# A change to a kernel

A Trainium2 kernel in raw Bass. Each change is traced through the code before it is run; then its result is given, and at the end why.

## The inputs

From the reference program:

~~~python
D_MODEL = 1024
BATCH = 1
SEQ = 512
DEPTH = 1
HEAD_DIM = 64
DIL_CONFIGS = ((128, 1), (512, 4), (2048, 16))
N_DIL_GROUPS = 3
DIL_HEADS = 4
DIL_WIDTH = DIL_HEADS * HEAD_DIM
MOBA_HEADS = 8
MOBA_WIDTH = MOBA_HEADS * HEAD_DIM
MOBA_BLOCK = 256
MOBA_TOPK = 3
MOBA_QCHUNK = 16
RMS_EPS = 1e-6
NEG_INF = -1e30
SPLIT_SIZES = (N_DIL_GROUPS * 3 * DIL_WIDTH, DIL_WIDTH, 3 * MOBA_WIDTH, MOBA_WIDTH, D_MODEL, D_MODEL)
IN_COLS = N_DIL_GROUPS * 3 * DIL_WIDTH + DIL_WIDTH + 4 * MOBA_WIDTH + 2 * D_MODEL
kernel_name = 'hybrid_dilated_moba_gated'
_drawn_inputs = setup_inputs
def setup_inputs(seed: int = 0) -> dict:
    key = jax.random.key(seed)
    ks = jax.random.split(key, 8)
    x = jax.random.normal(ks[0], (BATCH, SEQ, D_MODEL), jnp.float32)
    norm_g = 1.0 + 0.05 * jax.random.normal(ks[1], (DEPTH, D_MODEL), jnp.float32)
    w_in = jax.random.normal(ks[2], (DEPTH, D_MODEL, IN_COLS), jnp.float32) * D_MODEL ** -0.5
    b_merge = 0.1 * jax.random.normal(ks[3], (DEPTH, 2 * D_MODEL), jnp.float32)
    w_pa = jax.random.normal(ks[4], (DEPTH, DIL_WIDTH, D_MODEL), jnp.float32) * DIL_WIDTH ** -0.5
    w_pb = jax.random.normal(ks[5], (DEPTH, MOBA_WIDTH, D_MODEL), jnp.float32) * MOBA_WIDTH ** -0.5
    w_out = jax.random.normal(ks[6], (DEPTH, D_MODEL, D_MODEL), jnp.float32) * D_MODEL ** -0.5
    final_g = 1.0 + 0.05 * jax.random.normal(ks[7], (D_MODEL,), jnp.float32)
    return {'x': x, 'norm_g': norm_g, 'w_in': w_in, 'b_merge': b_merge,
            'w_pa': w_pa, 'w_pb': w_pb, 'w_out': w_out, 'final_g': final_g}
def setup_inputs(seed=0):
    import zlib
    import numpy as np
    out = dict(_drawn_inputs(seed))
    spreads = {}
    factors = {'norm_g': 3.942, 'b_merge': 8.0}
    for name, (base, spread) in spreads.items():
        noise = np.random.default_rng([zlib.crc32(name.encode()), seed]).standard_normal(out[name].shape)
        drawn = base * np.exp(spread * noise) if base else spread * noise
        out[name] = jnp.asarray(drawn.astype(out[name].dtype))
    for name, factor in factors.items():
        out[name] = (out[name] * factor).astype(out[name].dtype)
    return out
~~~

## The kernel

This version passes the check below. Parts that the changes do not touch are left out, as marked.

~~~python
from contextlib import ExitStack
import concourse.bass as bass
from concourse import mybir
import numpy as np
F32 = mybir.dt.float32
F32R = mybir.dt.float32r
I32 = mybir.dt.int32
ALU = mybir.AluOpType
ACT = mybir.ActivationFunctionType
AX = mybir.AxisListType
P = 128
SEQ = 512
D = 1024
TT = SEQ // P
KT_D = D // P
HD = 64
HU = 4
UW = HU * HD
EPS = 1e-6
# ... lines 20 to 32 left out
C_RB = C_RA + D
# ... lines 34 to 36 left out
CHUNKS = []
for u, kind in enumerate(UNITS):
# ... lines 39 to 44 left out
ND = D // P
# ... lines 46 to 53 left out
NRING = 4
LOAD_OF = {item: n for n, item in enumerate(LOADS)}
def step_kind(n):
    return CHUNKS[n // 2][0]
def unit_step(u, kind, j):
    return 2 * [c[0] for c in CHUNKS[:3 * (u + 1)]].index(kind, 3 * u) + j
def stacks_before(n):
    return 2 * sum(1 for m in range(n) if stacks(m))
def k_stacks_before(n):
    return 2 * sum(1 for m in range(n) if stacks(m) and step_kind(m) == "k")
def pbank(n):
    return n % 2
def stacks(n):
    return n < 6 * NU and step_kind(n) in "kq" and UNITS[n // 6] in STACKED
def last_user(n):
    return max([m for m in range(n) if m % 2 == n % 2 and step_kind(m) != "y"], default=None)
def taken_count(n):
    return sum(1 for m in range(n + 1) if m % 2 == n % 2 and step_kind(m) != "y" and not stacks(m))
def ysteps(n):
    return sum(1 for m in range(n) if step_kind(m) == "y")
# ... lines 74 to 82 left out
        return [(P * i * (i + 1) // 2, P * (i + 1)) for i in range(TT)]
    if kind == BAND:
        return [(P, P), (256, 256), (512, 256), (768, 256)]
    return [(P * i, P) for i in range(TT)]
def pfill(kind, f):
    if kind == FULL:
        return P * f * (f + 1) // 2
    return 512 * f
def blocks(kind):
    out = []
    for i, (at, n) in enumerate(prow(kind)):
        for b in range(n // P):
            kt = b if kind == FULL else (i - n // P + 1 + b if kind == BAND else i)
            out.append((i, kt, at + P * b))
    return out
def minima(kind):
    if kind == FULL:
        return [(i, 1, i) for i in range(TT)]
# ... lines 101 to 106 stand in the diff
_s = _m = _t = 0
for h in range(NH):
    x = Head()
    x.n, x.unit, x.kind = h, h // HU, UNITS[h // HU]
    x.local, x.pair, x.part = h % HU, (h % HU) // 2, HD * (h % 2)
    x.fills, x.rows, x.blocks, x.minima = fills(x.kind), prow(x.kind), blocks(x.kind), minima(x.kind)
    x.s0, x.m0, x.t0 = _s, _m, _t
    x.tfills = -(-len(x.blocks) // 4)
    _s, _m, _t = _s + len(x.fills), _m + len(x.minima), _t + x.tfills
    HEADS.append(x)
def scores_slot(h):
    return 6 * (h // HU + 1) + h % HU
SCORES = {scores_slot(h): h for h in range(NH)}
TURNS = {scores_slot(h) + 1: h for h in range(NH)}
VALUES = {scores_slot(h) + 2: h for h in range(NH)}
MISC = []
COEF = scores_slot(NDIL * HU - 1) + 3
MISC += [(COEF + 2 + 3 * c + g, "a", (c, g)) for c in range(2) for g in range(NDIL)]
# ... lines 125 to 130 left out
def gated_in(slot):
    return [n for n, (w, c) in enumerate(GATED)
            if (GATED_A if w == "a" else GATED_B).get(slot) == c]
def hybrid_layer_program(nc, x, norm_g, w_in, b_merge, w_pa, w_pb, w_out, final_g, out):
    stats_dram = nc.dram_tensor("stats_by_position", (SEQ, NDIL * 8), F32, kind="Internal").ap()
    top = ExitStack()
    with top:
        def sb(name, shape, dt, stack=top):
            return stack.enter_context(nc.sbuf_tensor(name, shape, dt))
        def sem(name):
            return top.enter_context(nc.semaphore(name))
        raw = sb("raw", [P, NRAW, 2048], F32)
        w_hi = sb("w_hi", [P, NRING, 1024], F32R)
        w_lo = sb("w_lo", [P, NRING, 1024], F32R)
        gat_hi = sb("gat_hi", [P, 6, SEQ], F32R)
        gat_lo = sb("gat_lo", [P, 6, SEQ], F32R)
        d_quad = sb("d_quad", [P, P], F32)
        d_hex = sb("d_hex", [P, P], F32)
        ident = sb("ident", [P, P], F32)
# ... lines 150 to 162 stand in the diff
        dstack.close()
        fg = sb("fg", [P, D], F32)
        hstack = ExitStack()
        hT_hi = sb("hT_hi", [P, KT_D, SEQ], F32R, hstack)
        hT_lo = sb("hT_lo", [P, KT_D, SEQ], F32R, hstack)
        xstack = ExitStack()
        xs = sb("xs", [P, TT, D], F32, xstack)
        squares = sb("squares", [P, TT, D], F32, xstack)
        xstack.close()
        astack = ExitStack()
        probs = sb("probs", [P, 2, 1280], F32, astack)
        fstack = ExitStack()
        KTf = sb("KTf", [P, 2, 4 * SEQ], F32, fstack)
        QTf = sb("QTf", [P, 2, 2 * SEQ], F32, fstack)
        fstack.close()
        KTs = sb("KTs", [P, HU, 2, SEQ], F32R, astack)
        QTs = sb("QTs", [P, HU, SEQ], F32R, astack)
        Vs = sb("Vs", [P, 2, TT, UW], F32, astack)
        probsT = sb("probsT", [P, 1280], F32, astack)
        o_dil = sb("o_dil", [P, NDIL, TT, UW], F32, astack)
        o_full = sb("o_full", [P, TT, 2 * UW], F32, astack)
        zf = sb("zf", [P, 6, SEQ], F32, astack)
        dil_T = sb("dil_T", [P, 2, SEQ], F32, astack)
        stats = sb("stats", [P, TT, NDIL * 8], F32, astack)
        stats3 = sb("stats3", [P, NDIL * TT, NDIL, 8], F32, astack)
        gmin = sb("gmin", [P, NDIL * TT, HU], F32, astack)
        gdif = sb("gdif", [P, NDIL * TT, NDIL, HU], F32, astack)
        gexp = sb("gexp", [P, NDIL * TT, NDIL, HU], F32, astack)
        gsum = sb("gsum", [P, NDIL * TT, NDIL, HU], F32, astack)
        gtot = sb("gtot", [P, NDIL * TT, HU], F32, astack)
        grec = sb("grec", [P, NDIL * TT, HU], F32, astack)
        coef = sb("coef", [P, NDIL * TT, HU], F32, astack)
        fmin = sb("fmin", [P, 2 * HU, TT], F32, astack)
        fsum = sb("fsum", [P, 2 * HU, TT], F32, astack)
        frec = sb("frec", [P, 2 * HU, TT], F32, astack)
        astack.close()
        hstack.close()
# ... lines 200 to 206 stand in the diff
        mrg_lo = sb("mrg_lo", [P, ND, SEQ], F32R)
        ysum = sb("ysum", [P, 2, SEQ], F32)
        ps = top.enter_context(nc.psum_tensor("ps", [P, 8, 512], F32))
# ... lines 210 to 216 stand in the diff
        raw_in = [sem(f"raw_in{i}") for i in range(NRAW)]
        first_half_in = [sem(f"first_half_in{i}") for i in range(2)]
        const_step = sem("const_step")
        consts_ready = sem("consts_ready")
        squared = sem("squared")
        act_chain = sem("act_chain")
        dve_chain = sem("dve_chain")
        var_ready = sem("var_ready")
        rstd_ready = sem("rstd_ready")
        x_scaled = sem("x_scaled")
        vecs_turned = sem("vecs_turned")
        gb_ready = sem("gb_ready")
        x_turned = sem("x_turned")
        hT_hi_ready = sem("hT_hi_ready")
        hT_lo_ready = sem("hT_lo_ready")
        hi_ready = sem("hi_ready")
        lo_ready = sem("lo_ready")
# ... lines 234 to 249 left out
        valued = sem("valued")
        values_taken = sem("values_taken")
        stats_out = sem("stats_out")
        stats_in = sem("stats_in")
        gdif_ready = sem("gdif_ready")
        gexp_ready = sem("gexp_ready")
        o_scaled = sem("o_scaled")
        dil_gated = sem("dil_gated")
        gated_hi = sem("gated_hi")
        gated_lo = sem("gated_lo")
        y_taken = sem("y_taken")
        merged = sem("merged")
        mrg_hi_ready = sem("mrg_hi_ready")
        mrg_lo_ready = sem("mrg_lo_ready")
        out_ready = sem("out_ready")
        res_in = [sem(f"res_in{i}") for i in range(2)]
        res_added = sem("res_added")
# ... lines 267 to 273 stand in the diff
        w_pb_t = w_pb.rearrange("(k p) c -> p k c", p=P)
        w_out_t = w_out.rearrange("(k p) c -> p k c", p=P)
        x_t = x.rearrange("b (n p) d -> p (b n) d", p=P)
        out_t = out.rearrange("b (n p) d -> p (b n) d", p=P)
        def raw_waits(item, half=0):
            if item == ("w", 0):
                return first_half_in[half], 16
            n = LOAD_OF[item]
            count = 0
            for m in range(n % NRAW, n + 1, NRAW):
                k, c = LOADS[m]
                count += 0 if m == 0 else 32 if k == "w" and CHUNKS[c][0] == "y" else 16
            return raw_in[n % NRAW], count
        def halves_before(n):
            return (2 * sum(1 for k, _ in LOADS[:n + 1] if k == "w"),
                    2 * sum(1 for k, _ in LOADS[:n + 1] if k == "out"))
        def raw_half(n):
            slot = LOAD_OF[("w", n // 2)] % NRAW
            kt = 6 if step_kind(n) == "y" else KT_D
# ... lines 293 to 295 left out
        def raw_out(k):
            return raw[:, LOAD_OF[("out", k // 2)] % NRAW, D * (k % 2):D * (k % 2) + D]
        def wo(part, k):
            a, b = (wo_a_hi, wo_b_hi) if part == "hi" else (wo_a_lo, wo_b_lo)
            return a[:, k, :] if k < 5 else b[:, k - 5, :]
        def pair_ring(t, n):
            at = n // 2 * 2 % NRING
            return t[:, at:at + 2, :]
# ... lines 304 to 319 left out
        def halves(e):
            return slice(HD * e, HD * e + HD), slice(HD - HD * e, 2 * HD - HD * e)
# ... lines 322 to 325 left out
        def proj_taken_wait(eng, n):
            if stacks(n) and step_kind(n) == "k":
                eng.wait_ge(k_low, k_stacks_before(n) + 2)
            elif stacks(n):
# ... lines 330 to 334 left out
        def _(sp):
            for i in range(TT):
                sp.dma_start(xs[:, i, :], x_t[:, i, :]).then_inc(x_in[i], 16)
            for n, (k, c) in enumerate(LOADS):
                if n >= NRAW:
                    ring_n, out_n = halves_before(n - NRAW)
                    sp.wait_ge(hi_ready, ring_n)
                    sp.wait_ge(lo_ready, ring_n)
                    if out_n:
                        sp.wait_ge(wo_hi_ready, out_n)
                        sp.wait_ge(wo_lo_ready, out_n)
                slot, s = raw[:, n % NRAW, :], raw_in[n % NRAW]
                if k == "out":
                    sp.dma_start(slot.rearrange("p (k c) -> p k c", k=2), w_out_t[:, 2 * c:2 * c + 2, :]).then_inc(s, 16)
                elif CHUNKS[c][0] == "y":
                    at = CHUNKS[c][1]
                    dst = slot[:, 0:6 * 256].rearrange("p (k c) -> p k c", k=6)
                    sp.dma_start(dst[:, 0:2, :], w_pa_t[:, :, at:at + 256]).then_inc(s, 16)
                    sp.dma_start(dst[:, 2:6, :], w_pb_t[:, :, at:at + 256]).then_inc(s, 16)
                else:
                    at = CHUNKS[c][1]
                    dst = slot.rearrange("p (k c) -> p k c", k=KT_D)
                    if n == 0:
                        sp.dma_start(dst[:, :, 0:P], w_in_t[:, :, at:at + P]).then_inc(first_half_in[0], 16)
                        sp.dma_start(dst[:, :, P:256], w_in_t[:, :, at + P:at + 256]).then_inc(first_half_in[1], 16)
                    else:
                        sp.dma_start(dst, w_in_t[:, :, at:at + 256]).then_inc(s, 16)
            sp.wait_ge(masked, _s)
            sp.dma_start(fg[:, :], final_g.partition_broadcast(P)).then_inc(fg_in, 16)
            sp.wait_ge(projected, NS - 2)
# ... lines 365 to 379 stand in the diff
            def link(ins):
                ins.then_inc(const_step, 1)
                steps[0] += 1
                pool.wait_ge(const_step, steps[0])
            link(nc.gpsimd.memset(ident[:], 0.0))
            nc.gpsimd.affine_select(out=ident[:], in_=ident[:], compare_op=ALU.not_equal, fill=1.0, base=0,
                                    pattern=[[-1, P]], channel_multiplier=1).then_inc(consts_ready, 1)
            pool.wait_ge(consts_ready, 1)
            def lows(n):
                pool.wait_ge(hi_ready, n + 1)
                s, count = raw_waits(("w", n // 2), n % 2)
                pool.wait_ge(s, count)
                if n >= NRING:
                    pool.wait_ge(projected, n - 2)
                src, kt = raw_half(n)
                nc.gpsimd.tensor_tensor(ring(w_lo, n, kt), src, ring(w_hi, n, kt).bitcast(F32),
                                        ALU.subtract).then_inc(lo_ready, 1)
            link(nc.gpsimd.iota(d_full[:], [[-1, 512]], base=384, channel_multiplier=1,
                                allow_small_or_imprecise_dtypes=True))
            link(nc.gpsimd.affine_select(out=d_full[:], in_=d_full[:], compare_op=ALU.is_ge, fill=BIG, base=384,
                                         pattern=[[-1, 512]], channel_multiplier=1))
            band = d_band[:].rearrange("p (a c) -> p a c", a=2)
            link(nc.gpsimd.iota(band, [[0, 2], [-1, 256]], base=P, channel_multiplier=1,
                                allow_small_or_imprecise_dtypes=True))
            link(nc.gpsimd.affine_select(out=band, in_=band, compare_op=ALU.is_ge, fill=BIG, base=P,
                                         pattern=[[0, 2], [-1, 256]], channel_multiplier=1))
            link(nc.gpsimd.affine_select(out=band, in_=band, compare_op=ALU.is_ge, fill=BIG, base=0,
                                         pattern=[[0, 2], [1, 256]], channel_multiplier=-1))
            link(nc.gpsimd.iota(d_quad[:], [[-4, P]], base=0, channel_multiplier=4,
                                allow_small_or_imprecise_dtypes=True))
            link(nc.gpsimd.affine_select(out=d_quad[:], in_=d_quad[:], compare_op=ALU.is_ge, fill=BIG, base=0,
# ... lines 411 to 421 left out
        def _(pe):
            pe.wait_ge(consts_ready, 1)
            for _ in range(WARM):
                pe.matmul(ps[:, 0, 0:P], ident[:, :], ident[:, :], start=True, stop=True)
            for i in range(TT):
                pe.wait_ge(x_scaled, i + 1)
                for k in range(KT_D):
                    if i == TT - 1 and k == 7:
                        pe.wait_ge(gb_ready, 1)
                    last = pe.transpose(ps[:, k, P * i:P * i + P], xs[:, i, P * k:P * k + P], ident[:, :])
                last.then_inc(x_turned, 1)
                if i == TT - 2:
                    pe.wait_ge(vec_in, 32)
                    pe.transpose(ps[:, 7, SEQ - 24:SEQ], vecs[:, :], ident[0:24, 0:24]).then_inc(vecs_turned, 1)
# ... lines 436 to 446 left out
            def step_pieces(n):
                kind = step_kind(n)
# ... lines 449 to 463 left out
                def column_tile(k):
# ... lines 465 to 468 left out
                    last = term(ps[:, pbank(n), :], k, KT_D, ring(w_hi, n, KT_D)[:, k, :],
                                ring(w_lo, n, KT_D)[:, k, :], hT_hi[:, k, :], hT_lo[:, k, :],
                                hh_count=k + 1 if n == 0 else 0)
                    if k == KT_D - 1:
                        last.then_inc(projected, 1)
                def value_rows(i, ks):
                    kind_u = UNITS[n // 6]
                    t = 2 * (n % 2) + i
                    for k in ks:
                        hh, hl = (rows_of(kind_u, h[:, k, :], t) for h in (hT_hi, hT_lo))
                        wh, wl = (pair_ring(w, n)[:, :, P * k:P * k + P] for w in (w_hi, w_lo))
                        o = ps[:, pbank(n), UW * i:UW * i + UW].rearrange("p (j c) -> p j c", j=2)
                        pe.matmul(o, hh, wh, start=(k == 0), stop=False)
                        pe.matmul(o, hl, wh, start=False, stop=False)
                        last = pe.matmul(o, hh, wl, start=False, stop=(k == KT_D - 1))
                    if i == 1 and ks[-1] == KT_D - 1:
                        last.then_inc(projected, 1)
                def branches(ks):
                    for k in ks:
                        b = k >= 2
                        last = term(ps[:, ybank(n) + b, :], k - 2 * b, 4 if b else 2, ring(w_hi, n, 6)[:, k, :],
# ... lines 490 to 492 left out
                if kind == "v":
                    pieces = [lambda i=i, k=k: value_rows(i, [k, k + 1]) for i in range(2) for k in range(0, KT_D, 2)]
                elif kind == "y":
                    pieces = [lambda k=k: branches([k, k + 1]) for k in range(0, 6, 2)]
                else:
                    pieces = [lambda k=k: column_tile(k) for k in range(KT_D)]
# ... lines 499 to 501 left out
            def turn_misc(m, what, at):
                if m:
                    pe.wait_ge(misc_taken, m)
                if what == "a":
                    c, g = at
                    pe.wait_ge(o_scaled, g + 1)
                    src = [o_dil[:, g, t, P * c:P * c + P] for t in range(TT)]
                else:
                    pe.wait_ge(values_taken, NDIL * HU + 2 * at + 2)
                    src = [o_full[:, t, P * at:P * at + P] for t in range(TT)]
                for t in range(TT):
                    last = pe.transpose(ps[:, MB, P * t:P * t + P], src[t], ident[:, :])
                last.then_inc(misc_ready, 1)
            def scores(h, f):
# ... lines 516 to 524 left out
                bank = ps[:, SB + (h.s0 + f) % 2, :]
                for i, at, k0, nk in h.fills[f][2]:
                    rows = slice(P * i, P * i + P)
                    if h.kind in STACKED:
                        nk = max(nk, 256)
                        for part in range(2):
                            last = pe.matmul(bank[:, at:at + nk], QTs[:, h.local, rows],
                                             KTs[:, h.local, part, k0:k0 + nk], start=(part == 0), stop=(part == 1))
                    else:
                        K, Q = (t[h.part:h.part + HD, h.pair, 0:SEQ] for t in (KTf, QTf))
                        last = pe.matmul(bank[:, at:at + nk], Q[:, rows], K[:, k0:k0 + nk], start=True, stop=True)
                last.then_inc(scored, 1)
            def turns(h, f):
                for f in [f]:
                    if h.t0 + f >= 2:
                        turn_taken_wait(pe, h.t0 + f - 2)
                    for b, (i, _, at) in enumerate(h.blocks[4 * f:4 * f + 4]):
                        pe.wait_ge(exp_ready, TT * h.n + i + 1)
                        last = pe.transpose(ps[:, TB + (h.t0 + f) % 2, P * b:P * b + P],
                                            probs[:, h.n % 2, at:at + P], ident[:, :])
                    last.then_inc(turned, 1)
            def values(h):
# ... lines 547 to 549 left out
                    pe.wait_ge(values_taken, h.n)
                for j in range(2):
                    proj_taken_wait(pe, unit_step(h.unit, "v", j))
                for i in range(TT):
                    mine = [(b, kt) for b, (q, kt, _) in enumerate(h.blocks) if q == i]
                    for b, kt in mine:
                        last = pe.matmul(ps[:, PVB, HD * i:HD * i + HD], probsT[:, P * b:P * b + P],
                                         Vs[:, h.unit % 2, kt, HD * h.local:HD * h.local + HD],
                                         start=((b, kt) == mine[0]), stop=((b, kt) == mine[-1]))
                last.then_inc(valued, 1)
            for s in range(NS):
                score, turn = [], []
                if s in SCORES:
                    h = HEADS[SCORES[s]]
                    score = [lambda h=h, f=f: scores(h, f) for f in range(len(h.fills))]
                if s in TURNS:
                    h = HEADS[TURNS[s]]
                    turn = [lambda h=h, f=f: turns(h, f) for f in range(h.tfills)]
# ... lines 568 to 577 stand in the diff
                    piece()
# ... lines 579 to 585 stand in the diff
                    proj_taken_wait(pe, NS - 3)
                    proj_taken_wait(pe, NS - 4)
# ... lines 588 to 602 stand in the diff
                    last = pe.matmul(o, ml, wo("hi", k)[:, cols], start=False, stop=(k == KT_D - 1))
                    if k == KT_D - 1:
                        last.then_inc(out_ready, 1)
        @block.scalar
        def _(act):
            def highs(n):
                s, count = raw_waits(("w", n // 2), n % 2)
                act.wait_ge(s, count)
                if n == 2:
                    act.wait_ge(hi_ready, 2)
                if n >= NRING:
                    act.wait_ge(projected, n - 2)
                src, kt = raw_half(n)
                nc.scalar.copy(ring(w_hi, n, kt), src).then_inc(hi_ready, 1)
            def wo_highs(k):
                s, count = raw_waits(("out", k // 2))
                act.wait_ge(s, count)
                if k == 0:
# ... lines 621 to 628 left out
            nc.scalar.activation(unread[:], ident[:, 0:1], ACT.Sqrt)
            for i in range(TT):
                act.wait_ge(x_in[i], 16)
                nc.scalar.activation(squares[:, i, :], xs[:, i, :], ACT.Square,
                                     accum_out=ss[:, i:i + 1]).then_inc(squared, 1)
                act.wait_ge(var_ready, i + 1)
                nc.scalar.activation(rstd[:, i:i + 1], rvar[:, i:i + 1], ACT.Sqrt).then_inc(rstd_ready, 1)
# ... lines 636 to 638 left out
            for k in range(KT_D):
                nc.scalar.activation(hT_hi[:, k, :], ps[:, k, :], ACT.Copy,
                                     scale=gb[:, k:k + 1]).then_inc(hT_hi_ready, 1)
            def take_step(n):
                kind = step_kind(n)
                u, j = n // 6, n % 2
                src = ps[:, pbank(n), :]
                if kind in ("q", "v") or (kind == "k" and UNITS[u] in STACKED):
# ... lines 647 to 649 left out
                    if kind in "kq" and UNITS[u] in STACKED:
                        for e in range(2):
                            same, _ = halves(e)
                            dst = KTs[same, 2 * j + e, 0, :] if kind == "k" else QTs[same, 2 * j + e, :]
                            nc.scalar.activation(dst, src[same, :], ACT.Copy,
                                                 scale=HD ** -0.5 if kind == "q" else 1.0).then_inc(split_hi, 1)
                    elif kind == "q":
                        nc.scalar.activation(residue_major(UNITS[u], QTf[:, j, 0:SEQ]),
                                             residue_order(UNITS[u], src), ACT.Copy,
                                             scale=HD ** -0.5).then_inc(proj_taken[pbank(n)], 1)
# ... lines 660 to 664 left out
                elif kind == "z":
                    act.wait_ge(projected, n + 1)
                    nc.scalar.activation(zf[:, n - NZ0, :], src, ACT.Tanh, scale=0.5).then_inc(z_tanh, 1)
                elif kind in ("ra", "rb"):
# ... lines 669 to 675 left out
                    nc.scalar.activation(gate[:, 2 * b + j, :], src, ACT.Tanh, scale=0.5,
                                         bias=hbias[:, 8 * b + c:8 * b + c + 1]).then_inc(proj_taken[pbank(n)], 1)
            def take_turns(h):
                for f in range(h.tfills):
                    if (h.t0 + f) % 2 == 0:
# ... lines 681 to 684 left out
                        nc.scalar.copy(probsT[:, 512 * f:512 * f + n],
                                       ps[:, TB, 0:n]).then_inc(turn_taken[0], 1)
            def exps(h):
                for i, (at, n) in enumerate(h.rows):
                    k = [a <= i < a + c for a, c, _ in h.minima].index(True)
                    act.wait_ge(min_ready, h.m0 + k + 1)
                    row = probs[:, h.n % 2, at:at + n]
                    nc.scalar.activation(row, row, ACT.Exp, bias=nmin(h, i), scale=-1.0,
                                         accum_out=psum_den(h, i)).then_inc(exp_ready, 1)
            def by_position(g):
                if DIL[g] == 1:
                    return [(stats_dram.rearrange("(n p) c -> p n c", p=P), slice(0, P))]
                return [(stats_dram.rearrange("(p n) c -> p n c", p=P), slice(0, P))]
            n_out = [0]
            def store_stats(g):
                act.wait_ge(exp_ready, TT * HU * (g + 1))
                for view, part in by_position(g):
                    act.dma_start(view[:, :, 8 * g:8 * g + 8], stats[part, :, 8 * g:8 * g + 8]).then_inc(stats_out, 16)
                    n_out[0] += 1
            def load_stats():
                act.wait_ge(stats_out, 16 * n_out[0])
                for g in range(NDIL):
                    for view, part in by_position(g):
                        dst = stats3[part, TT * g:TT * g + TT, :, :].rearrange("p n g c -> p n (g c)")
# ... lines 709 to 713 left out
            for s in range(NS):
# ... lines 715 to 718 left out
                if s and step_kind(s - 1) == "y":
# ... lines 720 to 729 left out
                        if w == "a":
                            act.wait_ge(dil_gated, c + 1)
                        else:
                            act.wait_ge(misc_taken, [m[1:] for m in MISC].index(("b", c)) + 1)
                        t = c if w == "a" else 2 + c
                        nc.scalar.copy(gat_hi[:, t, :], zf[:, t, :]).then_inc(gated_hi, 1)
                if s in SCORES:
                    exps(HEADS[SCORES[s]])
                if s in TURNS:
                    take_turns(HEADS[TURNS[s]])
                for g in range(NDIL):
                    if s == scores_slot(HU * g + 3) + 1:
                        store_stats(g)
                if s == COEF - 1:
                    load_stats()
                if s == COEF:
                    act.wait_ge(gdif_ready, 1)
# ... lines 747 to 760 stand in the diff
            def link(ins):
                ins.then_inc(dve_chain, 1)
                chain[0] += 1
                dve.wait_ge(dve_chain, chain[0])
            def scale_rows(i):
                dve.wait_ge(rstd_ready, i + 1)
                nc.vector.tensor_scalar(xs[:, i, :], xs[:, i, :], rstd[:, i:i + 1], None,
                                        ALU.mult).then_inc(x_scaled, 1)
            for i in range(TT):
                dve.wait_ge(squared, i + 1)
                link(nc.vector.tensor_scalar(var[:, i:i + 1], ss[:, i:i + 1], 1.0 / D, EPS, ALU.mult, ALU.add))
                nc.vector.reciprocal(rvar[:, i:i + 1], var[:, i:i + 1]).then_inc(var_ready, 1)
                scale_rows(i)
            dve.wait_ge(vecs_turned, 1)
            link(nc.vector.tensor_copy(gb[:], ps[:, 7, SEQ - 24:SEQ]))
            nc.vector.tensor_scalar(hbias[:], gb[:, 8:24], 0.5, None, ALU.mult).then_inc(gb_ready, 1)
            dve.wait_ge(hi_ready, 1)
# ... lines 778 to 780 left out
            for k in range(KT_D):
                dve.wait_ge(hT_hi_ready, k + 1)
                nc.vector.scalar_tensor_tensor(out=hT_lo[:, k, :], in0=ps[:, k, :], scalar=gb[:, k:k + 1],
                                               in1=hT_hi[:, k, :].bitcast(F32), op0=ALU.mult,
# ... lines 785 to 789 left out
            def stack_parts(n):
                src = ps[:, pbank(n), :]
                for e in range(2):
                    same, other = halves(e)
                    dve.wait_ge(split_hi, stacks_before(n) + e + 1)
                    if step_kind(n) == "q":
                        hi, lo = (QTs[rows, 2 * (n % 2) + e, :] for rows in (same, other))
                        nc.vector.scalar_tensor_tensor(out=lo, in0=src[same, :], scalar=HD ** -0.5,
                                                       in1=hi.bitcast(F32), op0=ALU.mult,
# ... lines 799 to 803 left out
            def copy_parts(n):
                for e in range(2):
                    same, other = halves(e)
                    k = KTs[:, 2 * (n % 2) + e, :, :]
                    dve.wait_ge(k_low, k_stacks_before(n) + e + 1)
                    nc.vector.tensor_copy(k[other, :, :], k[same, :, :].bitcast(F32)).then_inc(stacked, 1)
            def take_step(n):
                kind, u, j = step_kind(n), n // 6, n % 2
                if kind in "kq" and UNITS[u] in STACKED:
                    stack_parts(n)
                elif kind == "k":
                    dve.wait_ge(projected, n + 1)
                    dve.wait_ge(scored, before_in_place(n))
                    nc.vector.tensor_copy(residue_major(UNITS[u], KTf[:, j, 0:SEQ]),
                                          residue_order(UNITS[u], ps[:, pbank(n), :])).then_inc(proj_taken[pbank(n)], 1)
                elif kind == "z":
                    z = zf[:, n - NZ0, :]
                    dve.wait_ge(z_tanh, n - NZ0 + 1)
                    nc.vector.scalar_tensor_tensor(out=z, in0=z, scalar=1.0, in1=ps[:, pbank(n), :],
                                                   op0=ALU.add, op1=ALU.mult).then_inc(proj_taken[pbank(n)], 1)
            def take_misc(m, what, at):
                dve.wait_ge(misc_ready, m + 1)
                src = ps[:, MB, :]
                if what == "a":
                    c, g = at
# ... lines 829 to 831 left out
                    else:
                        dve.wait_ge(misc_taken, m)
                        acc = residue_order(g, acc)
                        nc.vector.tensor_tensor(acc, residue_major(g, src), acc, ALU.add).then_inc(misc_taken, 1)
                else:
                    z = zf[:, 2 + at, :]
                    proj_taken_wait(dve, NZ0 + 2 + at)
                    nc.vector.tensor_tensor(z, src, z, ALU.mult).then_inc(misc_taken, 1)
            def gate_dilated(c):
                n = GATED.index(("a", c))
                m = [w == "a" and at == (c, NDIL - 1) for _, w, at in MISC].index(True)
                dve.wait_ge(misc_taken, m + 1)
                proj_taken_wait(dve, NZ0 + c)
                nc.vector.tensor_tensor(zf[:, c, :], dil_T[:, c, :], zf[:, c, :], ALU.mult).then_inc(dil_gated, 1)
# ... lines 846 to 851 left out
            def take_turns(h):
                for f in range(h.tfills):
                    if (h.t0 + f) % 2 == 1:
# ... lines 855 to 858 left out
                        nc.vector.tensor_copy(probsT[:, 512 * f:512 * f + n],
                                              ps[:, TB + 1, 0:n]).then_inc(turn_taken[1], 1)
            def mask_fill(h, f):
                lo, hi, _ = h.fills[f]
# ... lines 863 to 866 left out
                src = ps[:, SB + (h.s0 + f) % 2, lo:hi]
                at = pfill(h.kind, f)
                dst = probs[:, h.n % 2, at + lo:at + hi]
# ... lines 870 to 876 left out
                nc.vector.scalar_tensor_tensor(out=dst, in0=dist, scalar=SLOPE[h.n], in1=src, op0=ALU.mult,
                                               op1=ALU.subtract).then_inc(masked, 1)
            def min_rows(h, k):
                i, n, f = h.minima[k]
                dve.wait_ge(masked, h.s0 + f + 1)
                at, w = h.rows[i]
                src = probs[:, h.n % 2, at:at + n * w].rearrange("p (i c) -> p i c", i=n)
# ... lines 884 to 894 left out
            def take_values(h):
                dve.wait_ge(valued, h.n + 1)
                src = ps[:, PVB, 0:UW].rearrange("p (t c) -> p t c", t=TT)
# ... lines 898 to 900 left out
                else:
                    n = h.n - NDIL * HU
                    dve.wait_ge(exp_ready, TT * (h.n + 1))
                    link(nc.vector.reciprocal(frec[:, n, :], fsum[:, n, :]))
                    nc.vector.tensor_tensor(o_full[:, :, HD * n:HD * n + HD], src,
                                            frec[:, n, :].unsqueeze(2).broadcast_to([P, TT, HD]),
                                            ALU.mult).then_inc(values_taken, 1)
            def coef_begin():
                dve.wait_ge(stats_in, 16 * NDIL)
                m = [stats3[:, :, g, 0:HU] for g in range(NDIL)]
                link(nc.vector.tensor_tensor(gmin[:], m[0], m[1], ALU.min))
                link(nc.vector.tensor_tensor(gmin[:], gmin[:], m[2], ALU.min))
                nc.vector.tensor_tensor(gdif[:], gmin[:].unsqueeze(2).broadcast_to([P, NDIL * TT, NDIL, HU]),
                                        stats3[:, :, :, 0:HU], ALU.subtract).then_inc(gdif_ready, 1)
            def coef_end():
                dve.wait_ge(gexp_ready, 1)
                link(nc.vector.tensor_tensor(gsum[:], gexp[:], stats3[:, :, :, HU:2 * HU], ALU.mult))
                link(nc.vector.tensor_tensor(gtot[:], gsum[:, :, 0, :], gsum[:, :, 1, :], ALU.add))
                link(nc.vector.tensor_tensor(gtot[:], gtot[:], gsum[:, :, 2, :], ALU.add))
                link(nc.vector.reciprocal(grec[:], gtot[:]))
                for g in range(NDIL):
                    r = slice(TT * g, TT * g + TT)
                    last = nc.vector.tensor_tensor(coef[:, r, :], gexp[:, r, g, :], grec[:, r, :], ALU.mult)
                    link(last)
            def scale_group(g):
# ... lines 926 to 928 left out
                nc.vector.tensor_tensor(o, o, c.unsqueeze(2).broadcast_to([P, TT * HU, HD]),
                                        ALU.mult).then_inc(o_scaled, 1)
            def merge(n):
# ... lines 932 to 937 left out
                link(nc.vector.scalar_tensor_tensor(out=ysum[:, 0, :] if d % 2 == 0 else ysum[:, 1, :],
                                                    in0=gate[:, j, :], scalar=1.0, in1=ps[:, ybank(n), :],
                                                    op0=ALU.add, op1=ALU.mult))
                g = gate[:, 2 + j, :]
                nc.vector.scalar_tensor_tensor(out=g, in0=g, scalar=1.0, in1=ps[:, ybank(n) + 1, :], op0=ALU.add,
                                               op1=ALU.mult).then_inc(y_taken, 1)
                dve.wait_ge(y_taken, d + 1)
                acc = ysum[:, d % 2, :]
                nc.vector.tensor_tensor(acc, acc, g, ALU.add).then_inc(merged, 1)
                dve.wait_ge(mrg_hi_ready, d + 1)
                nc.vector.tensor_tensor(mrg_lo[:, d, :], acc, mrg_hi[:, d, :].bitcast(F32),
                                        ALU.subtract).then_inc(mrg_lo_ready, 1)
            dve.wait_ge(consts_ready, 2)
            apart = d_hex[:].bitcast(I32)
            link(nc.vector.tensor_scalar(apart, apart, 3, None, ALU.bitwise_and))
            link(nc.vector.tensor_scalar(d_hex[:], apart, 1.0, BIG, ALU.min, ALU.mult))
            link(nc.vector.tensor_tensor(d_hex[:], d_hex[:], d_quad[:], ALU.max))
            for s in range(NS):
                if s:
                    take_step(s - 1)
                if s and step_kind(s - 1) == "y":
                    merge(s - 1)
                if s == 2 * OUT_AT - 3:
                    for k in range(4):
                        wo_lows(k)
                if s >= NS - 2:
                    for k in (4, 5) if s == NS - 2 else (6, 7):
# ... lines 965 to 976 stand in the diff
                if s == COEF:
                    coef_begin()
                if s == COEF + 1:
                    coef_end()
                if COEF < s <= COEF + NDIL:
                    scale_group(s - COEF - 1)
                if s in GATED_A:
                    gate_dilated(GATED_A[s])
                for n in gated_in(s - 1):
                    gated_lows(n)
            merge(NS - 1)
# ... lines 988 to 1010 stand in the diff
    import concourse.bacc as bacc
    from concourse.bass_utils import run_bass_kernel_spmd
    nc = bacc.Bacc("TRN2", target_bir_lowering=False, num_devices=1)
    arrays, args = {}, []
    for name in _INS:
        a = np.ascontiguousarray(inputs[name])
        if name in _FLAT:
            a = a.reshape(a.shape[1:])
        arrays[f"in_{name}"] = a
        args.append(nc.dram_tensor(f"in_{name}", a.shape, mybir.dt.from_np(a.dtype), kind="ExternalInput").ap())
    out = nc.dram_tensor("out_0", (1, SEQ, D), F32, kind="ExternalOutput").ap()
    hybrid_layer_program(nc, *args, out)
    r = run_bass_kernel_spmd(nc, [arrays], core_ids=[0])
    return r.results[0]["out_0"]
~~~

## The check

Each version is built for the chip and then run in the instruction-level simulator with its race detector on. The run must end, and the outputs must be finite and agree with the reference within bounds. A version can fail by a data race, a semaphore race, a deadlock, NaN or inf, wrong values, a read of memory that it has not written, or a refusal by the build. The simulator fills memory that was never written with NaN and refuses most reads of bytes that still belong to an earlier tile. The race detector takes semaphore waits and drains, with what follows from them, as order. Queue order serves between TensorE's matmuls and transposes, except in the row-tile case below; on another engine it does not order a compute instruction's write after an earlier compute instruction's read, whatever the distance. It also counts as data races, when nothing orders them, two engines on one PSUM bank and 32-partition quadrant, reads included; two matmuls from different row tiles of one tiling mode into one bank and quadrant; and two Pool instructions in which different Q7 cores both read or both write the same 16 partitions, the cores being counted from each operand's start partition. A wait on an engine's compute instruction covers its earlier compute instructions. Most reads of SBUF or PSUM bytes last written under another tensor's name are refused, padding included.

## Change 1, to the kernel above

~~~diff
--- before.py
+++ after.py
@@ -101,6 +101,10 @@
     if kind == BAND:
         return [(0, 1, 0), (1, 1, 0), (2, 2, 1)]
     return [(0, TT, 0)]
+GROUPS = [(i, 512 * e, 512) for i in range(TT) for e in range(2)]
+GROUPS[-1:] = [(TT - 1, 512, 256), (TT - 1, 768, 256)]
+def groups_of(i):
+    return [g for g, (tile, _, _) in enumerate(GROUPS) if tile == i]
 class Head:
     pass
 HEADS = []
@@ -150,13 +154,14 @@
         vecs = sb("vecs", [24, P], F32)
         gb = sb("gb", [P, 24], F32)
         hbias = sb("hbias", [P, 16], F32)
-        ss = sb("ss", [P, 16], F32)
+        ss = sb("ss", [P, TT], F32)
+        out_ss = sb("out_ss", [P, len(GROUPS)], F32)
         unread = sb("unread", [P, 1], F32)
         var = sb("var", [P, TT], F32)
         rvar = sb("rvar", [P, TT], F32)
-        mean0 = sb("mean0", [P, TT], F32)
+        mean = sb("mean", [P, len(GROUPS)], F32)
         rms = sb("rms", [P, TT], F32)
-        rstd = sb("rstd", [P, 8], F32)
+        rstd = sb("rstd", [P, 2 * TT], F32)
         dstack = ExitStack()
         d_full = sb("d_full", [P, 512], F32, dstack)
         d_band = sb("d_band", [P, 512], F32, dstack)
@@ -200,7 +205,10 @@
         wo_b_hi = sb("wo_b_hi", [P, 3, D], F32R)
         wo_b_lo = sb("wo_b_lo", [P, 3, D], F32R)
         res = sb("res", [P, 2, D], F32)
-        gate = sb("gate", [P, 4, SEQ], F32)
+        wstack = ExitStack()
+        gate = sb("gate", [P, 4, SEQ], F32, wstack)
+        wstack.close()
+        weighted = sb("weighted", [P, 2, D], F32)
         wo_a_hi = sb("wo_a_hi", [P, 5, D], F32R)
         wo_a_lo = sb("wo_a_lo", [P, 5, D], F32R)
         mrg_hi = sb("mrg_hi", [P, ND, SEQ], F32R)
@@ -210,7 +218,7 @@
         def ybank(n):
             return SB if ysteps(n) % 2 == 0 else TB
         SB, TB, PVB, MB = 2, 4, 6, 7
-        OUT_BANKS = [6, 7, 0, 1, 2, 3, 4, 5]
+        OUT_BANKS = [6, 7, 0, 1, 2, 3, 4, 5, 6]
         x_in = [sem(f"x_in{i}") for i in range(TT)]
         vec_in = sem("vec_in")
         fg_in = sem("fg_in")
@@ -267,7 +275,8 @@
         res_squared = sem("res_squared")
         out_rms = sem("out_rms")
         out_done = sem("out_done")
-        out_mean0 = sem("out_mean0")
+        out_mean = sem("out_mean")
+        weighed = sem("weighed")
         stored = [sem(f"stored{i}") for i in range(2)]
         w_in_t = w_in.rearrange("(k p) c -> p k c", p=P)
         w_pa_t = w_pa.rearrange("(k p) c -> p k c", p=P)
@@ -365,15 +374,16 @@
             for i in range(2):
                 sp.dma_start(res[:, i, :], x_t[:, i, :]).then_inc(res_in[i], 16)
             for i in range(TT):
-                for e in range(2):
-                    half = slice(512 * e, 512 * e + 512)
-                    sp.wait_ge(out_done, 2 * i + e + 1)
-                    sp.dma_start(out_t[:, i, half], res[:, i % 2, half]).then_inc(stored[i % 2], 16)
+                for g in groups_of(i):
+                    cols = slice(GROUPS[g][1], GROUPS[g][1] + GROUPS[g][2])
+                    sp.wait_ge(out_done, g + 1)
+                    sp.dma_start(out_t[:, i, cols], weighted[:, i % 2, cols]).then_inc(stored[i % 2], 16)
                 if i + 2 < TT:
-                    sp.wait_ge(stored[i % 2], 32)
+                    sp.wait_ge(res_squared, groups_of(i)[-1] + 1)
+                    sp.wait_ge(weighed, groups_of(i)[-1] + 1)
                     sp.dma_start(res[:, i % 2, :], x_t[:, i + 2, :]).then_inc(res_in[i % 2], 16)
-            for i in range(2):
-                sp.wait_ge(stored[i], 64)
+            for b in range(2):
+                sp.wait_ge(stored[b], 16 * sum(1 for tile, _, _ in GROUPS if tile % 2 == b))
         @block.gpsimd
         def _(pool):
             steps = [0]
@@ -568,10 +578,11 @@
                 between = score[:2]
                 if s in VALUES:
                     between.append(lambda: values(HEADS[VALUES[s]]))
-                between += score[2:3] + turn[:1] + score[3:] + turn[1:]
+                between += score[2:] + turn[:2]
                 for m, (slot, what, at) in enumerate(MISC):
                     if slot == s:
                         between.append(lambda m=m, what=what, at=at: turn_misc(m, what, at))
+                between += turn[2:]
                 pieces = step_pieces(s)
                 n, m = len(pieces), len(between)
                 for i, piece in enumerate(pieces):
@@ -579,7 +590,8 @@
                     for other in between[m * i // n:m * (i + 1) // n]:
                         other()
             for i in range(TT):
-                banks = [OUT_BANKS[2 * i], OUT_BANKS[2 * i + 1]]
+                groups = groups_of(i)
+                banks = [OUT_BANKS[g] for g in groups]
                 if 2 in banks or 4 in banks:
                     pe.wait_ge(y_taken, ysteps(NS) - (4 in banks) * (ybank(NS - 1) != 4))
                 if 0 in banks:
@@ -588,15 +600,18 @@
                 if MB in banks:
                     pe.wait_ge(misc_taken, len(MISC))
                     pe.wait_ge(values_taken, NH)
-                order = [(k, e) for k in range(KT_D) for e in range(2)] if i == 0 else \
-                        [(k, e) for e in range(2) for k in range(KT_D)]
-                for k, e in order:
-                    if i == 0 and e == 0:
+                order = [(k, g) for k in range(KT_D) for g in groups] if i == 0 else \
+                        [(k, g) for g in groups for k in range(KT_D)]
+                for k, g in order:
+                    if g == 0:
                         pe.wait_ge(wo_lo_ready, k + 1)
                         pe.wait_ge(wo_hi_ready, k + 1)
                         pe.wait_ge(mrg_hi_ready, k + 1)
                         pe.wait_ge(mrg_lo_ready, k + 1)
-                    o, cols = ps[:, banks[e], :], slice(512 * e, 512 * e + 512)
+                    if g == len(GROUPS) - 1 and k == 0:
+                        pe.wait_ge(res_added, 1)
+                    _, at, n = GROUPS[g]
+                    o, cols = ps[:, OUT_BANKS[g], 0:n], slice(at, at + n)
                     mh, ml = mrg_hi[:, k, P * i:P * i + P], mrg_lo[:, k, P * i:P * i + P]
                     pe.matmul(o, mh, wo("hi", k)[:, cols], start=(k == 0), stop=False)
                     pe.matmul(o, mh, wo("lo", k)[:, cols], start=False, stop=False)
@@ -747,14 +762,15 @@
                     nc.scalar.activation(gexp[:], gdif[:], ACT.Exp).then_inc(gexp_ready, 1)
             merged_high(NS - 1)
             for i in range(TT):
-                for e in range(2):
-                    act.wait_ge(res_added, 2 * i + e + 1)
-                    nc.scalar.activation(ps[:, OUT_BANKS[2 * i + e], :], res[:, i % 2, 512 * e:512 * e + 512],
-                                         ACT.Square, accum_out=ss[:, 4 + 2 * i + e:5 + 2 * i + e]).then_inc(res_squared, 1)
-                act.wait_ge(out_mean0, i + 1)
-                act.wait_ge(res_squared, 2 * i + 2)
-                nc.scalar.activation(rms[:, i:i + 1], ss[:, 5 + 2 * i:6 + 2 * i], ACT.Sqrt, scale=1.0 / D,
-                                     bias=mean0[:, i:i + 1]).then_inc(out_rms, 1)
+                for g in groups_of(i):
+                    _, at, n = GROUPS[g]
+                    act.wait_ge(res_added, g + 1)
+                    nc.scalar.activation(ps[:, OUT_BANKS[g], 0:n], res[:, i % 2, at:at + n],
+                                         ACT.Square, accum_out=out_ss[:, g:g + 1]).then_inc(res_squared, 1)
+                act.wait_ge(out_mean, groups_of(i)[-1] - i)
+                act.wait_ge(res_squared, groups_of(i)[-1] + 1)
+                nc.scalar.activation(rms[:, i:i + 1], out_ss[:, g:g + 1], ACT.Sqrt, scale=1.0 / D,
+                                     bias=mean[:, g - 1:g]).then_inc(out_rms, 1)
         @block.vector
         def _(dve):
             chain = [0]
@@ -965,12 +981,12 @@
                         wo_lows(k)
                 if s in SCORES:
                     softmax_in(HEADS[SCORES[s]])
-                if s and stacks(s - 1) and step_kind(s - 1) == "k":
-                    copy_parts(s - 1)
                 if s in VALUES:
                     take_values(HEADS[VALUES[s]])
                 if s in TURNS:
                     take_turns(HEADS[TURNS[s]])
+                if s and stacks(s - 1) and step_kind(s - 1) == "k":
+                    copy_parts(s - 1)
                 for m, (slot, what, at) in enumerate(MISC):
                     if slot == s:
                         take_misc(m, what, at)
@@ -988,23 +1004,36 @@
             dve.wait_ge(fg_in, 16)
             for i in range(TT):
                 dve.wait_ge(res_in[i % 2], 16 * (i // 2 + 1))
-                r = res[:, i % 2, :]
-                for e in range(2):
-                    half = r[:, 512 * e:512 * e + 512]
-                    dve.wait_ge(out_ready, 2 * i + e + 1)
-                    nc.vector.scalar_tensor_tensor(out=half, in0=ps[:, OUT_BANKS[2 * i + e], :], scalar=0.25,
-                                                   in1=half, op0=ALU.mult, op1=ALU.add).then_inc(res_added, 1)
-                    if e == 0:
-                        dve.wait_ge(res_squared, 2 * i + 1)
-                        nc.vector.tensor_scalar(mean0[:, i:i + 1], ss[:, 4 + 2 * i:5 + 2 * i], 1.0 / D, EPS,
-                                                ALU.mult, ALU.add).then_inc(out_mean0, 1)
+                groups = groups_of(i)
+                for g in groups:
+                    _, at, n = GROUPS[g]
+                    part, cols = res[:, i % 2, at:at + n], slice(at, at + n)
+                    dve.wait_ge(out_ready, g + 1)
+                    nc.vector.scalar_tensor_tensor(out=part, in0=ps[:, OUT_BANKS[g], 0:n], scalar=0.25,
+                                                   in1=part, op0=ALU.mult, op1=ALU.add).then_inc(res_added, 1)
+                    dve.wait_ge(res_added, g + 1)
+                    if g == groups[0] and i >= 2:
+                        dve.wait_ge(stored[i % 2], 16 * len(groups_of(i - 2)))
+                    nc.vector.tensor_tensor(weighted[:, i % 2, cols], part, fg[:, cols],
+                                            ALU.mult).then_inc(weighed, 1)
+                    if g != groups[-1]:
+                        dve.wait_ge(res_squared, g + 1)
+                        if g == groups[0]:
+                            nc.vector.tensor_scalar(mean[:, g:g + 1], out_ss[:, g:g + 1], 1.0 / D, EPS,
+                                                    ALU.mult, ALU.add).then_inc(out_mean, 1)
+                        else:
+                            dve.wait_ge(out_mean, g - i)
+                            nc.vector.scalar_tensor_tensor(out=mean[:, g:g + 1], in0=out_ss[:, g:g + 1],
+                                                           scalar=1.0 / D, in1=mean[:, g - 1:g], op0=ALU.mult,
+                                                           op1=ALU.add).then_inc(out_mean, 1)
                 dve.wait_ge(out_rms, i + 1)
-                link(nc.vector.reciprocal(rstd[:, 4 + i:5 + i], rms[:, i:i + 1]))
-                for e in range(2):
-                    half = r[:, 512 * e:512 * e + 512]
-                    nc.vector.scalar_tensor_tensor(out=half, in0=half, scalar=rstd[:, 4 + i:5 + i],
-                                                   in1=fg[:, 512 * e:512 * e + 512], op0=ALU.mult,
-                                                   op1=ALU.mult).then_inc(out_done, 1)
+                link(nc.vector.reciprocal(rstd[:, TT + i:TT + i + 1], rms[:, i:i + 1]))
+                dve.wait_ge(weighed, groups[-1] + 1)
+                for g in groups:
+                    _, at, n = GROUPS[g]
+                    cols = weighted[:, i % 2, at:at + n]
+                    nc.vector.tensor_scalar(cols, cols, rstd[:, TT + i:TT + i + 1], None,
+                                            ALU.mult).then_inc(out_done, 1)
 _INS = ["x", "norm_g", "w_in", "b_merge", "w_pa", "w_pb", "w_out", "final_g"]
 _FLAT = {"w_in", "w_pa", "w_pb", "w_out"}
 def kernel(**inputs):
~~~

### Trace

1. Hunks in order.
- GROUPS: nine output column groups; tiles 0 to 2 have two groups of 512, tile 3 has (0,512), (512,256), (768,256). groups_of: 0→[0,1], 1→[2,3], 2→[4,5], 3→[6,7,8].
- ss shrinks to TT columns; out_ss (9), mean (9) are new; rstd stays 8 columns.
- gate goes into wstack, closed at once; weighted [P,2,D] follows and takes its place (4·512 = 2·1024 floats).
- OUT_BANKS gains a ninth entry, bank 6.
- Semaphores out_mean (for out_mean0) and weighed.
- SP stores read weighted; reload of res waits res_squared and weighed; final waits.
- PE slot interleave reordered: score[2:] + turn[:2], misc, turn[2:].
- PE output loop by group; ACT squares by group; DVE copy_parts moved after take_values and take_turns; DVE tail rewritten.

2. Space and aliasing. weighted occupies 2·1024·4 = 8192 bytes; gate 4·512·4 = 8192 bytes: same span, so wo_a_hi does not move. out_ss and mean add under 100 bytes before the stacks. "Most reads of SBUF or PSUM bytes last written under another tensor's name are refused": each weighted range is written by tensor_tensor before tensor_scalar or the store reads it. Closed, growth small.

3. Does weighted overwrite gate while gate is still in use? Gate is written by ACT Tanh, and by DVE merge (`out=g`), and read by DVE merge. The last merge is `merge(NS - 1)` on DVE. Its second half waits `y_taken, d + 1`, which covers both reads of ps and gate[:, j] (the earlier link waits for the first). The add `acc, acc, g` reads gate[:, 2+j] and increments merged; DVE then waits mrg_hi_ready d+1, which ACT raises after waiting merged (the copy reads ysum). That gives order, through merged→ACT→mrg_hi_ready. Besides, the first weighted write waits out_ready 1, which follows PE waits on mrg_lo_ready 8 (k=7), a later DVE instruction. Earlier merges are covered likewise. ACT's gate writes precede the merges that read them. Closed.

4. PE loop. i=0: groups 0,1, banks 6,7, order k-major; waits under g==0 for each k. i=1: banks 0,1; i=2: banks 2,3; i=3: banks 4,5,6. Waits `2 in banks`, `4 in banks`, unchanged. For i=3, MB=7 not in banks. Bank 6 reuse: g=8 waits res_added 1 before its first matmul. Bank 6 was read by DVE's res_added for g=0, then written by ACT's Square into `ps[:, OUT_BANKS[0], 0:512]`, waiting res_added 1. So PE's g=8 matmul start=True writes bank 6, and ACT's square of g=0 also writes bank 6. What orders ACT's square of g=0 before PE's g=8 matmul? PE waits only res_added ≥ 1, which precedes the ACT square. Is there any other wait on PE later? PE's waits in the i=1..3 iterations: y_taken, the proj_taken_wait for banks 0 and 1, misc; all concern projections and the merge, done before. Nothing derives from res_squared. Hence ACT's Square write to bank 6 partitions 0-127 and PE's matmul write to the same bank are unordered.

5. Test that on both sides. Does ACT square write bank 6? `nc.scalar.activation(ps[:, OUT_BANKS[g], 0:n], ...)` with g=0: OUT_BANKS[0]=6. Yes. Does the PE wait in g=8 indirectly cover it? res_added 1 is incremented by DVE group 0's instruction; ACT's square comes after it. DVE's later res_squared wait (`g != groups[-1]`, g=0: wait res_squared 1) comes after the increment, so does not reach res_added value 1. Reaching res_added 2 would have carried it, because DVE waits res_squared 1 between g=0 and g=1. The PE wait has threshold 1 alone. The lines left out at 588-590ish concern `0 in banks` proj_taken_wait, seen as NS-3, NS-4. No cover.

6. Does the detector see it as a race by time or by ordering? The check says semaphore waits, drains and what follows from them are order; "two engines on one PSUM bank and 32-partition quadrant" count. The wall time apart is large (g=8 begins after groups 1 to 7, some 170 matmuls), but time is not order in that rule. The Trainium skill's PSUM page says any two engines on one bank and quadrant must be kept apart by semaphore. The square's output is junk, so a late landing would corrupt g=8's sum.

7. Could the accumulated semaphore value help otherwise? PE waits res_added≥1 at a time when res_added might be higher, but the order taken is from the value waited. Not closed.

8. DVE tail. i=0: g=0: wait out_ready 1, res_added 1, weighted, res_squared 1, mean[0], out_mean 1. g=1: add, weighted; last, none. ACT: waits out_mean groups[-1]-i = 1-0=1; i=1: 3-1=2; i=2: 5-2=3; i=3: 8-3=5. out_mean totals: one per tile 0..2 (3), tile 3: g=6 →4, g=7 →5. `out_mean, g - i` at g=7: 4, mean[6] ready. Right. ACT's sqrt uses out_ss[:, last], mean[:, g-1]: tile 0 mean[0], tile 3 mean[7]. Right; `g` is the leftover loop variable. mean in1 is [P,1], out [P,1]: legal.

9. Stores. weighted slot reuse: i=2 waits stored[0] ≥ 32, i=3 stored[1] ≥ 32. Two increments of 16 each for tiles 0 and 1. Final: b=0 groups 4 → 64; b=1 groups 2+3=5 → 80. Right. Two stores in flight on one semaphore, but the wait is the full total. res reload: res_squared 2 and weighed 2 for tile 0; the DVE add into res is covered by res_added. Closed. res_in second wait 32 as before.

10. Reorder of PE between and DVE. For a FULL head tfills are 3 (10 blocks) and score fills: score[2:] first, then turn[:2], misc, turn[2:]. DVE: softmax_in, take_values, take_turns, then copy_parts, then take_misc. Score fill 2 needs bank SB reuse after masking of fill 0, which DVE does in softmax_in ahead of everything. Turn 2 needs turn_taken of turn 0, on ACT; DVE take_turns does fill parity 1. Misc on PE before turn[2:] waits misc_taken m, from earlier slots or an earlier m in the same slot. If two misc entries shared a slot, PE misc m+1 would wait DVE take_misc m, which comes after take_turns needing turn[2:], a cycle. "a" slots are COEF+2+3c+g: c=0: +2..+4, c=1: +5..+7, distinct; the "b" slots lie in left-out lines. copy_parts later than take_turns: the stacked K is needed by next-unit scores, not by the same slot's turns. No cycle in the printed lines.

11. Finding: bank 6 has PE's g=8 matmuls and ACT's g=0 Square write unordered, on every schedule as the ordering rule counts it. It is met at the end of the run, after everything else closes; deadlock from step 10 is only possible through unseen slots. The forecast is a data race on PSUM bank 6.

Verdict before the run: it fails with a data race (chance of passing: 8 in 100).

### Result

The version failed with a data race.

~~~text
PsumBankConflict: PSUM bank conflict (core 0): PE WRITE(ps) and the earlier Activation WRITE(ps) both use PSUM bank 6, partitions 0-31, and nothing orders them: the earlier instruction is Activation instruction #268 and engine PE is only synchronized with Activation instructions through #267.
Prior Instruction I-4085 : ACT Activation wait:S[res_added]>=1 out=[dt.float32@ps_set+3072:[[4096, 128], [1, 512]], dt.float32@out_ss_set:[[9, 128], [1, 1]]] in=[dt.float32@res_set:[[2048, 128], [1, 512]], 0, 1, 0] func=ActivationFunctionType.Square  update:S[res_squared]++1
Current Instruction I-3433 :  PE Matmult wait:S[res_added]>=1 out=[dt.float32@ps_set+3072:[[4096, 128], [1, 256]]] in=[dt.float32r@wo_a_hi_set+768:[[5120, 128], [1, 256]], dt.float32r@mrg_hi_set+384:[[4096, 128], [1, 128]]] start_tensor_calc=True stop_tensor_calc=False tile_size=(128, 128) tile_position=(0, 0) 
~~~

## Trying a fix

Step 4 already found this fault. Activation I-4085, numbered #268, squares group 0 into bank 6 and raises `res_squared`. Matmult I-3433 starts group 8 there after `res_added` 1 alone, which leaves PE synchronized only through #267. PE needs `res_squared` 1.

~~~diff
--- before.py
+++ after.py
@@ -610,5 +610,5 @@
                         pe.wait_ge(mrg_lo_ready, k + 1)
                     if g == len(GROUPS) - 1 and k == 0:
-                        pe.wait_ge(res_added, 1)
+                        pe.wait_ge(res_squared, 1)
                     _, at, n = GROUPS[g]
                     o, cols = ps[:, OUT_BANKS[g], 0:n], slice(at, at + n)
~~~

The first count of `res_squared` comes from the group 0 square, which itself waited for `res_added` 1. The new wait therefore orders both ACT's write and DVE's earlier read of bank 6 before group 8. It adds no cycle, since that square needs only group 0's matmuls. No space changes. The remaining risk is a fault later in tile 3's three-group tail, but its mean, store and semaphore counts agree as printed. Chance of passing: 93 in 100.

The patched version passed the check.

The pass confirms that `res_squared` 1 orders group 8 after the Square, and it cures the race; the patched version was not run on a chip. It gives up no usable overlap. "PE needs `res_squared` 1" is too strong: `res_added` 2 would also carry the order. "that square needs only group 0's matmuls" is false: its `res_added` wait also rests on `fg_in` and `res_in`. No cycle follows, since neither of these waits for group 8.

## Why change 1 failed

The message reports the check's bank and quadrant rule. The Square's 512 columns of bank 6 also cover the 256 that group 8 writes, so the two writes are unordered on the same bytes as well. Before the change `OUT_BANKS` named each of the eight banks once, so no output group met an earlier group's Square. The Trainium skill's PSUM page says the hardware does not arbitrate: a collision raises `PSUM_COLLISION`. Between group 0's last matmul, which the Square needs, and group 8's first stand 147 matmuls, so an overlap on a chip is improbable but not excluded (not run).

The trace in hindsight. Step 4 decided it, and step 5 rightly added that `res_added` 2 would have carried the order.

Step 4 is false in listing the misc waits among those of iterations 1 to 3: they stand under `if MB in banks`, which holds only for tile 0; its conclusion is unaffected. Step 5 is false in calling lines of that loop left out: its waits are all printed.

Step 6 is false in "after groups 1 to 7, some 170 matmuls" as the gap: tile 0 alternates its two groups per `k`, so after group 0's last matmul come 3 of group 1 and 6·24 of groups 2 to 7, 147.

Step 10 is false in saying that DVE masks "in softmax_in ahead of everything": `take_step(s - 1)`, and where they fall due `merge` and `wo_lows`, come first in the slot. It is also false in "Turn 2 needs turn_taken of turn 0, on ACT": the parity is `(h.t0 + f) % 2`, so for an odd `h.t0` DVE takes turn 0. Likewise DVE's `take_turns` needs turn 2 only for an odd `h.t0`, so the cycle that step names would need that too. Its possible cycle rested on left-out "b" slots; the patched version keeps that slot order and passed, which settles the doubt for the check. Step 3's ACT side of `merged` rests partly on left-out lines.

To carry over. When a PSUM bank gets a further use, list every engine that touched it last, scratch outputs included, and see that the new use is ordered after every one of those accesses. An increment that only started one of them does not give that order.
